# A change to a kernel

A Trainium2 kernel in Tile. Each change is traced through the code before it is run; then its result is given, and at the end why.

## The inputs

From the reference program:

~~~python
D_MODEL = 1024
BATCH = 1
SEQ = 256
DEPTH = 2
HEAD_DIM = 64
ATTN_HEADS = 8
ATTN_WIDTH = ATTN_HEADS * HEAD_DIM
GLA_HEADS = 4
GLA_DK = 64
GLA_DV = 128
GLA_K_WIDTH = GLA_HEADS * GLA_DK
GLA_V_WIDTH = GLA_HEADS * GLA_DV
GLA_GATE_RANK = 16
GLA_TAU = 16.0
GLA_CHUNK = 64
MIX_WIDTH = ATTN_WIDTH + GLA_V_WIDTH
IN_WIDTH = 3 * ATTN_WIDTH + 2 * GLA_K_WIDTH + 2 * GLA_V_WIDTH + GLA_GATE_RANK
D_FF = -(-8 * D_MODEL // (3 * 256)) * 256
ROPE_THETA = 500000.0
ROPE_DIM = HEAD_DIM // 4
DILATED_PATTERNS = ((128, 1), (512, 4), (2048, 16))
N_PATTERNS = len(DILATED_PATTERNS)
N_KEYS = DILATED_PATTERNS[0][0] // DILATED_PATTERNS[0][1] + 1
Q_BLOCK = 128
RMS_EPS = 1e-6
F32 = jnp.float32
DEPTH_2 = 1
N_HEADS_FOX = 8
N_HEADS_MOBA = 8
FOX_WIDTH = N_HEADS_FOX * HEAD_DIM
MOBA_WIDTH = N_HEADS_MOBA * HEAD_DIM
MIX_WIDTH_2 = FOX_WIDTH + MOBA_WIDTH
IN_WIDTH_2 = 3 * FOX_WIDTH + 3 * MOBA_WIDTH + N_HEADS_FOX
MOBA_BLOCK = 256
MOBA_TOPK = 3
MOBA_Q_CHUNK = 64
TOP_K = 4
def setup_inputs(seed=0):
    out = dict(first_inputs(seed))
    for name, value in second_inputs(seed + 1).items():
        if name != "x":
            out[name + "_2"] = value
    return out
def setup_inputs(seed=0):
    import zlib
    import numpy as np
    out = dict(_drawn_inputs(seed))
    spreads = {}
    factors = {'b_ada_2': 4.525,
     'g_pre_mix_2': 6.004,
     'g_post_mix_2': 5.861,
     'b_forget_2': 8.0,
     'rel_bias_2': 3.91,
     'g_pre_ffn_2': 2.726,
     'g_post_ffn_2': 8.0,
     'b_router_2': 6.478,
     'b_gate_up_2': 8.0,
     'b_down_2': 52.876}
    for name, (base, spread) in spreads.items():
        noise = np.random.default_rng([zlib.crc32(name.encode()), seed]).standard_normal(out[name].shape)
        drawn = base * np.exp(spread * noise) if base else spread * noise
        out[name] = jnp.asarray(drawn.astype(out[name].dtype))
    for name, factor in factors.items():
        out[name] = (out[name] * factor).astype(out[name].dtype)
    return out
~~~

## The kernel

This version passes the check below. Parts that the changes do not touch are left out, as marked.

~~~python
import math
from contextlib import ExitStack, contextmanager
import numpy as np
import concourse.bass as bass
import concourse.tile as tile
from concourse import mybir
F32 = mybir.dt.float32
BF16 = mybir.dt.bfloat16
F32R = mybir.dt.float32r
I32 = mybir.dt.int32
U32 = mybir.dt.uint32
AF = mybir.ActivationFunctionType
ALU = mybir.AluOpType
AX = mybir.AxisListType
PSUM = bass.MemoryType.PSUM
DRAM = bass.MemoryType.DRAM
P = 128
T = 256
D = 1024
KC = D // P
DFF = 2816
NF = DFF // P
NE = 32
# ... lines 24 to 26 left out
AHEAD = 2
# ... lines 28 to 33 left out
C_IOTA = P
def constants():
    c = np.zeros((P, NCST), np.float32)
    p = np.arange(P)
    half = 8
# ... lines 39 to 44 left out
    mult = ((dist >= 0) & (dist <= 128)).astype(np.int64)
# ... lines 46 to 62 left out
        same = (u // n) == (t // n)
        right = (t % n >= n // 2)[0]
        msk[:, P + i * 64:P + (i + 1) * 64] = (same & (u % n < n // 2))[:, right]
    idio = np.zeros((P, 2 * P), np.float32)
    idio[p, p] = 1.0
# ... lines 68 to 79 left out
def kernel_body(ctx, tc, I, out, stop=None, dbg=None):
    nc = tc.nc
    V, S, G, TE = nc.vector, nc.scalar, nc.gpsimd, nc.tensor
    cpool = ctx.enter_context(tc.tile_pool(name="cpool", bufs=1))
    xpool = ctx.enter_context(tc.tile_pool(name="xpool", bufs=1))
# ... lines 85 to 91 left out
    def nm(s):
        uid[0] += 1
        return f"{s}_{uid[0]}"
    def ps():
        return psum.tile([P, 512], F32, tag="ps", name=nm("ps"))
# ... lines 97 to 102 left out
    idio = cpool.tile([P, 2 * P], F32, name="idio")
# ... lines 104 to 107 left out
    gate = cpool.tile([P, 2, NE], F32, name="gate")
    posm = cpool.tile([P, 2, NE], F32, name="posm")
# ... lines 110 to 117 left out
        G.tensor_scalar(out=r[:, :n], in0=ss, scalar1=1.0 / width, scalar2=EPS, op0=ALU.mult, op1=ALU.add)
        G.tensor_tensor(out=r[:, :n], in0=r[:, :n], in1=mhalf[:, :n], op=ALU.pow)
        return r
    def square_sum(src, dst, scale=1.0):
        S.activation(jpool.tile([P, 512], BF16, tag="junk", name=nm("junk"))[:, :src.shape[1]], src, AF.Square, scale=scale, accum_out=dst)
    def rstd_row(halves, junk=None):
# ... lines 124 to 129 left out
        G.tensor_scalar(out=r[:, :1], in0=ss[:, 0:1], scalar1=ss[:, 1:2], scalar2=EPS, op0=ALU.add, op1=ALU.add)
        G.tensor_tensor(out=r[:, :1], in0=r[:, :1], in1=mhalf[:, :1], op=ALU.pow)
        return r
    def gain(row, queue=nc.scalar):
        g = npool.tile([P, D], F32, tag="gain", name=nm("gain"), bufs=3)
        queue.dma_start(g, row.partition_broadcast(P))
        return g
    def halves(a):
        return [a[:, i * 512:(i + 1) * 512] for i in range(2)]
# ... lines 139 to 158 left out
        def h(self, kc, tok=slice(0, T)):
            return self.hi[kc // 4][:, kc % 4, tok]
        def l(self, kc, tok=slice(0, T)):
# ... lines 162 to 173 left out
    def toks(t):
        return slice(t * P, (t + 1) * P)
# ... lines 176 to 201 left out
        TE.matmul(o, lhsT=ah, rhs=bh, start=first, stop=False)
        TE.matmul(o, lhsT=al, rhs=bh, start=False, stop=False)
        TE.matmul(o, lhsT=ah, rhs=bl, start=False, stop=last)
# ... lines 205 to 220 left out
    def mm_tok(o, x, piece, k0, nk, ks, t):
        wh, wl = piece.split()
        for k in range(2):
            kc = k0 + k
            sl = slice(k * 512, (k + 1) * 512)
            mm3(o, x.h(kc, toks(t)), x.l(kc, toks(t)), wh[:, sl], wl[:, sl], kc == ks[0], kc == ks[1])
    def mm_feat(o, x, piece):
        wh, wl = piece.split()
        for kc in range(KC):
            sl = slice(kc * P, (kc + 1) * P)
            mm3(o, wh[:, sl], wl[:, sl], x.h(kc), x.l(kc), kc == 0, kc == KC - 1)
    def side(todo, n=1):
        for _ in range(n):
            if todo:
                todo.pop(0)()
    def gemm_tok(w, c0, x, todo):
        o = [ps(), ps()]
        for i, p in enumerate(load_tok(w, c0, 0) + load_tok(w, c0, 4)):
            for t in range(2):
                mm_tok(o[t], x, p, 2 * i, KC, (0, KC - 1), t)
            side(todo)
        return o
    class First:
# ... lines 244 to 261 left out
        def run(self, x, stores, late, done):
# ... lines 263 to 269 left out
            for t in range(2):
                o = [ps(), ps()]
                for b, pieces in zip(o, self.pieces):
                    for i, p in enumerate(pieces):
                        mm_tok(b, x, p, 2 * i, KC, (0, KC - 1), t)
# ... lines 275 to 281 left out
    def gemm_feat(w, c0, x, evac, todo):
        for i in range(2):
            for j, p in enumerate(load_feat(w, c0 + 256 * i)):
                o = ps()[:, :T]
# ... lines 286 to 288 left out
    class Out:
# ... lines 290 to 292 left out
        def load(self, g):
            return [(half, 4 * g + 2 * i, p) for half in range(2) for i, p in enumerate(load_tok(self.w, half * 512, 4 * g))]
        def front(self, x, todo):
            self.banks = [[ps(), ps()] for _ in range(2)]
            for half, k0, p in self.load(0):
                for t in range(2):
                    mm_tok(self.banks[t][half], x, p, k0, KC, (0, KC - 1), t)
                side(todo)
            self.back = self.load(1)
        def rear(self, x, t, ready=None):
            for i, (half, k0, p) in enumerate(self.back):
                mm_tok(self.banks[t][half], x, p, k0, KC, (0, KC - 1), t)
                if i == 1 and ready is not None:
                    ready()
    def attention(qT, kbd, v1, bias, dst):
        sa, sb, sc = [], [], []
        for u in range(4):
# ... lines 310 to 312 left out
            def scores(t=t, h0=h0, nk=nk, st=st):
                s = st["s"] = mix.tile([P, 4, T], F32, tag="s", name=nm("s"), bufs=2)
                for pr in range(2):
                    q = ps()
                    qv = q[:, :2 * nk].rearrange("p (a k) -> p a k", a=2)
                    blk = h0 // 2 + pr
                    TE.matmul(qv, lhsT=qT[:, blk, toks(t)], rhs=kbd[:, blk, :, :nk], start=True, stop=True)
                    V.tensor_tensor(out=s[:, 2 * pr:2 * pr + 2, :nk], in0=qv, in1=bias(t, h0 + 2 * pr, 2), op=ALU.add)
# ... lines 321 to 326 left out
            def transposes(t=t, st=st):
                s = st["s"]
                pT = st["pT"] = mix.tile([P, 2, 4, P], F32, tag="pT", name=nm("pT"), bufs=2)
                for kt in range(t + 1):
                    q = ps()
                    for j in range(4):
                        TE.transpose(q[:, j * P:(j + 1) * P], s[:, j, kt * P:(kt + 1) * P], ident)
                    (V.tensor_copy if kt else S.copy)(pT[:, kt].rearrange("p a b -> p (a b)"), q)
            def values(t=t, h0=h0, st=st):
                o = ps()
                ov = o[:, :4 * 65].rearrange("p (a d) -> p a d", a=4)
                for j in range(4):
                    for kt in range(t + 1):
                        TE.matmul(ov[:, j, :], lhsT=st["pT"][:, kt, j, :], rhs=v1[:, kt, h0 + j, :], start=kt == 0, stop=kt == t)
                rec = small(4, "rec")
                V.reciprocal(rec, ov[:, :, 64])
                V.tensor_tensor(out=dst[:, t, h0 * 64:(h0 + 4) * 64].rearrange("p (a d) -> p a d", a=4), in0=ov[:, :, :64],
                                in1=rec.unsqueeze(2).to_broadcast([P, 4, 64]), op=ALU.mult)
# ... lines 345 to 348 left out
    def qk_transpose(src, t, dst, diag, scale):
        q = ps()
        for b in range(4):
            TE.transpose(q[:, b * P:(b + 1) * P], src[:, b * P:(b + 1) * P], ident)
        qv = q.rearrange("p (b k) -> p b k", b=4)
        if diag:
            for a in range(2):
                rows = slice(64 * a, 64 * a + 64)
                (V.tensor_copy if a else S.copy)(dst[rows, :, a, toks(t)], qv[rows])
        else:
            S.activation(dst[:, :, toks(t)], qv, AF.Copy, scale=scale)
    def rope(src, t):
# ... lines 361 to 365 left out
        V.tensor_tensor(out=a, in0=v, in1=cs[:, 0:8].unsqueeze(1).unsqueeze(1).to_broadcast(ab), op=ALU.mult)
        V.tensor_tensor(out=b, in0=v, in1=cs[:, 8:16].unsqueeze(1).unsqueeze(1).to_broadcast(ab), op=ALU.mult)
        V.tensor_tensor(out=v[:, :, 0, :], in0=a[:, :, 0, :], in1=b[:, :, 1, :], op=ALU.subtract)
        V.tensor_tensor(out=v[:, :, 1, :], in0=a[:, :, 1, :], in1=b[:, :, 0, :], op=ALU.add)
    def log_sigmoid(dst, z, shape, post):
        e = mix.tile(shape, F32, tag="pT", name=nm("lse"), bufs=2)
        V.scalar_tensor_tensor(e, z, -1.0, z, ALU.mult, ALU.min)
        S.activation(e, e, AF.Exp)
        S.activation(e, e, AF.Ln, bias=1.0)
# ... lines 375 to 377 left out
    def ada_step():
        g, half = divmod(ada["at"], 2)
        i = g % 6
        ada["at"] += 1
        if i + half == 0:
            ada["m"] = npool.tile([P, 512], F32, tag="mod", name=nm("modm"))
            ada["c"] = npool.tile([P, 24], F32, tag="modc", name=nm("modc"))
            ada["b"] = npool.tile([24, P], F32, tag="modb", name=nm("modb"))
            nc.sync.dma_start(ada["b"], I["b_ada"].rearrange("o (a f) -> (o a) f", f=P)[4 * g:4 * g + 24])
        m, col, row = ada["m"], ada["c"], ada["b"]
        r = wtile()
        nc.sync.dma_start(r.rearrange("p (k f) -> p k f", k=4), I["w_ada"][half * 512:(half + 1) * 512, g * 512:(g + 1) * 512].rearrange("(k p) f -> p k f", p=P))
        for k in range(4):
            w, c = r[:, k * 512:(k + 1) * 512], cond[:, 4 * half + k:4 * half + k + 1]
            if half + k:
                V.scalar_tensor_tensor(m, w, c, m, ALU.mult, ALU.add)
            else:
                V.tensor_scalar(out=m, in0=w, scalar1=c, scalar2=None, op0=ALU.mult)
        if half:
            q = ps()
            for j in range(4):
                TE.matmul(q[:, 4 * j:4 * j + 4], lhsT=m[:, j * P:(j + 1) * P], rhs=mhalf, start=True, stop=True)
            V.tensor_scalar_mul(col[:, 4 * i:4 * i + 4], q[:, 0:16].rearrange("p (a b) -> p a b", b=4)[:, :, 0], -2.0)
            if i == 5:
                q = ps()
                TE.transpose(q[0:24, :P], col, ident)
                V.tensor_tensor(out=row, in0=row, in1=q[0:24, :P], op=ALU.add)
                nc.scalar.dma_start(modd.rearrange("a (b f) -> (a b) f", f=P)[4 * g - 20:4 * g + 4], row)
    def mod_row(part, tag="xn", bufs=3):
        g = npool.tile([P, D], F32, tag=tag, name=nm("mod"), bufs=bufs)
        nc.scalar.dma_start(g, modd[part].partition_broadcast(P))
        return g
    def mixer1(lay, x, start, late, done, ready, gains):
        w = I["w_in"][lay]
        todo = []
        def tile_(shape, tag, bufs=1, dtype=F32):
            return mix.tile(shape, dtype, tag=tag, name=nm(tag), bufs=bufs)
        def f32r(tag, bufs=1, n=1024):
# ... lines 416 to 421 left out
        G.memset(kbd, 0.0)
        def rotated(o, t):
            a = tile_([P, 512], "s", 2)
            S.copy(a, o)
# ... lines 426 to 430 left out
        todo.append(start.run(x, [lambda: (f32r("big", 4), f32r("big", 4))] * 2 + [lambda: (f32r("pT", 2), f32r("pT", 2)), lambda: (f32r("A"), f32r("sr"))], late, first))
# ... lines 432 to 435 left out
        G.memset(v1[:, :, :, 64:65], 1.0)
        att = tile_([P, 2, 512], "att")
        def bias(t, h0, n):
            b = cst[:, C_DIL + (P if t == 0 else 0):C_DIL + T]
            return b.unsqueeze(1).to_broadcast([P, n, (t + 1) * P])
# ... lines 441 to 443 left out
        for t in range(2):
            S.copy(v1[:, t, :, :64], o[t].rearrange("p (a d) -> p a d", a=8))
        low = ps()[:, :T]
# ... lines 447 to 449 left out
        S.copy(lowT, low)
        G.memset(lowT[32:33, :], 1.0)
        G.memset(wg, 0.0)
# ... lines 453 to 456 left out
        def gates():
            z = tile_([P, 512], "pT", 2)
            q = ps()
            for t in range(2):
                TE.matmul(q[:, t * T:(t + 1) * T], lhsT=lowT[:, toks(t)], rhs=wg, start=True, stop=True)
            S.copy(z, q)
            log_sigmoid(z, z, [P, 512], 1.0 / 16.0)
            zv = z.rearrange("p (a b) -> p a b", a=2)
            S.copy(gh, zv)
# ... lines 466 to 469 left out
        G.memset(qbd, 0.0)
        def evac_gqk(b, o):
            if b < 2:
                for a in range(2):
                    rows = slice(64 * a, 64 * a + 64)
# ... lines 475 to 478 left out
        E = [[tile_([P, 8 * P], "big", 4) for _ in range(2)] for _ in range(2)]
        def decays(pr, t):
            for half in range(2):
                q = ps()
                c0 = t * P + half * 512
                TE.matmul(q, lhsT=gh[:, t, toks(pr)], rhs=wlev[:, c0:c0 + 512], start=True, stop=False)
                TE.matmul(q, lhsT=gl[:, t, toks(pr)], rhs=wlev[:, c0:c0 + 512], start=False, stop=True)
                S.activation(E[pr][t][:, half * 512:(half + 1) * 512], q, AF.Exp)
        if lay == 0:
            mskf = tile_([P, P + 7 * 64], "A")
            nc.scalar.dma_start(mskf, I["msk"])
            G.tensor_copy(msk, mskf)
        A = tile_([P, 2, 4, P], "A")
        X = tile_([P, 4, P], "X")
        G.memset(A, 0.0)
        kx = [None, None]
        def level(pr, t, i):
            Av = A[:, t, 2 * pr:2 * pr + 2, :]
            qs, ks = qbd[:, pr, t], kT[:, pr, toks(t)]
            if i < 0:
                q = ps()[:, :T]
                TE.matmul(q, lhsT=ks, rhs=qs, start=True, stop=True)
                V.copy_predicated(Av, msk[:, :P].unsqueeze(1).to_broadcast([P, 2, P]), q.rearrange("p (a k) -> p a k", a=2))
# ... lines 502 to 505 left out
            half = [P, 2, P // n, n // 2]
            e = E[pr][t][:, (1 - t + i) * P:(2 - t + i) * P]
            qt = tile_(half, "qt", 4)
            kt = tile_([P, P], "kt", 4)
            G.tensor_tensor(out=qt, in0=right(qs), in1=right(e.unsqueeze(1)).to_broadcast(half), op=ALU.mult)
            V.tensor_tensor(out=kt, in0=ks, in1=e, op=ALU.mult)
            q = ps()[:, :P]
            TE.matmul(q, lhsT=kt, rhs=qt.rearrange("p a b n -> p (a b n)"), start=True, stop=True)
            ms = msk[:, P + i * 64:P + (i + 1) * 64].rearrange("p (b n) -> p b n", n=n // 2)
            V.copy_predicated(right(Av), ms.unsqueeze(1).to_broadcast(half), q.rearrange("p (a b n) -> p a b n", a=2, n=n // 2))
        def cross(pr, t):
            if t == 0:
                kx[pr] = tile_([P, P], "kx", 2)
                V.tensor_tensor(out=kx[pr], in0=kT[:, pr, toks(0)], in1=E[pr][0][:, 0:P], op=ALU.mult)
            else:
                qx = tile_([P, 2, P], "qx", 1)
                e = E[pr][1][:, 7 * P:8 * P]
                G.tensor_tensor(out=qx, in0=qbd[:, pr, 1], in1=e.unsqueeze(1).to_broadcast([P, 2, P]), op=ALU.mult)
                qv = ps()[:, :T].rearrange("p (a k) -> p a k", a=2)
                TE.matmul(qv, lhsT=kx[pr], rhs=qx, start=True, stop=True)
                S.copy(X[:, 2 * pr:2 * pr + 2, :], qv)
# ... lines 527 to 532 left out
        def att_out(t):
# ... lines 534 to 536 left out
            V.scalar_tensor_tensor(att[:, t, :], att[:, t, :], r[:, 0:1], gmix[:, :512], ALU.mult, ALU.mult)
        def att_fill(t):
# ... lines 539 to 542 left out
            m.fill(att[:, t, :], (0,), toks(t))
# ... lines 544 to 546 left out
        for t in range(2):
            S.copy(gv[:, t, :], o[t])
# ... lines 549 to 552 left out
        for t in range(2):
            S.activation(sr[:, t, :], o[t], AF.Silu)
            V.tensor_tensor(out=sr[:, t, :], in0=sr[:, t, :], in1=gmix[:, 512:], op=ALU.mult)
        go = [tile_([P, 512], tag) for tag in ("gh", "gl")]
        def gla_out(t):
            q = ps()
            ov = q.rearrange("p (a d) -> p a d", a=4)
            for hd in range(4):
                if t == 1:
                    TE.matmul(ov[:, hd, :], lhsT=X[:, hd, :], rhs=gv[:, 0, toks(hd)], start=True, stop=False)
                TE.matmul(ov[:, hd, :], lhsT=A[:, t, hd, :], rhs=gv[:, t, toks(hd)], start=t == 0, stop=True)
# ... lines 564 to 567 left out
            for hd in range(4):
                V.scalar_tensor_tensor(go[t][:, toks(hd)], ov[:, hd, :], r[:, hd:hd + 1], sr[:, t, toks(hd)], ALU.mult, ALU.mult)
        def gla_fill(t):
            if t == 0:
                for part in (m.hi, m.lo):
                    part.append(tile_([P, 4, T], "pT", 2, F32R))
            m.fill(go[t], (1,), toks(t))
# ... lines 575 to 585 left out
    def ffn1(lay, x, start, late, done, ready):
        ah = ffn.tile([P, NF, T], F32R, tag="ah", name=nm("ah"))
        al = ffn.tile([P, NF, T], F32R, tag="al", name=nm("al"))
        def store():
            return [ffn.tile([P, 1024], F32R, tag="store", name=nm("store"), bufs=8) for _ in range(2)]
        def sg_tile():
            return ffn.tile([P, 512], F32, tag="sg", name=nm("sg"), bufs=2)
        def first(t, g, u):
            a = sg_tile()
            S.activation(a, g, AF.Silu)
            V.tensor_tensor(out=a, in0=a, in1=u, op=ALU.mult)
            return lambda: Split([ah[:, 0:4, :]], [al[:, 0:4, :]]).fill(a, (0,), toks(t))
        then = start.run(x, [store] * 4, late, first)
        for b in range(2, NF // 2):
            ws = [load_feat(I[name][lay], b * 256) for name in ("w_gate", "w_up")]
            for j in range(2):
                q = ps()
                for which in range(2):
                    mm_feat(q[:, which * T:(which + 1) * T], x, ws[which][j])
# ... lines 605 to 607 left out
                V.tensor_tensor(out=a, in0=a, in1=q[:, T:], op=ALU.mult)
                S.copy(ah[:, f, :], a)
                G.tensor_tensor(out=al[:, f, :], in0=a, in1=ah[:, f, :].bitcast(F32), op=ALU.subtract)
# ... lines 611 to 613 left out
        res = [[ps(), ps()], [ps(), ps()]]
        def mm_down(f, p, t, last=None):
# ... lines 616 to 618 left out
            for half in range(2):
                sl = slice(half * 512, (half + 1) * 512)
                mm3(res[t][half], ah[:, f, toks(t)], al[:, f, toks(t)], wh[:, sl], wl[:, sl], f == 0, last)
        pieces = []
        for b in range(NF // 2):
            r = wtile()
            nc.sync.dma_start(r.rearrange("p (k f) -> p k f", k=2), I["w_down"][lay][b * 256:(b + 1) * 256, :].rearrange("(k p) f -> p k f", p=P))
            for k in range(2):
                f = 2 * b + k
                pieces.append(Piece(r[:, k * D:(k + 1) * D], store if NF - 8 <= f < NF - 4 else None))
# ... lines 629 to 644 left out
    with ExitStack() as cx:
        jpool = cx.enter_context(tc.tile_pool(name="jpool", bufs=1))
        npool = cx.enter_context(tc.tile_pool(name="npool", bufs=1))
        wsp = cx.enter_context(tc.tile_pool(name="wsp", bufs=4))
        def xT():
            return Split(two(xpool.tile([P, KC, T], F32R, tag="xh", name=nm("xh"))), two(xpool.tile([P, KC, T], F32R, tag="xl", name=nm("xl"))))
        gpre = first_gain = gain(I["mix_pre_norm"][0], nc.sync)
# ... lines 652 to 658 left out
        cst = npool.tile([P, NCST], F32, name="cst")
        msk = npool.tile([P, P + 7 * 64], mybir.dt.uint8, name="msk")
        wlev = npool.tile([P, 9 * P], F32R, tag="wlev", name="wlev")
        cond = npool.tile([P, KC], F32, name="cond")
        def early():
            r = wtile()
            nc.scalar.dma_start(r[:, :9 * P], I["lev"])
            S.copy(wlev, r[:, :9 * P])
            rb = mix.tile([P, 8], F32, tag="kx", name="rb", bufs=2)
            G.memset(rb, 1.0)
            nc.gpsimd.dma_start(rb[0:NE, :], I["rel_bias"])
            oh = mix.tile([P, 384], F32, tag="X", name="oh")
            nc.gpsimd.dma_start(oh, I["oh"])
            q = ps()
            TE.matmul(q[0:8, :384], lhsT=rb, rhs=oh, start=True, stop=True)
            rv = mix.tile([8, 384], F32, tag="gkT", name="rv")
            V.tensor_copy(rv, q[0:8, :384])
            nc.gpsimd.dma_start(toep.rearrange("p a m -> a p m"), rv.unsqueeze(1).to_broadcast([8, P, 384]))
            S.activation(cond, cond, AF.Silu)
        def finish(gpost, gpre, shift, nxt):
            def done(t, banks):
                post_norm(t, banks, gpost())
                xn = normed(t, gpre(), shift=shift() if shift else None)
                return lambda: nxt.fill(xn, (0, 1), toks(t))
# ... lines 683 to 687 left out
        x.fill(xn0, (0, 1), toks(0))
# ... lines 689 to 693 left out
        late = lambda: x.fill(xn1, (0, 1), toks(1))
        for lay in range(2):
            g = {}
            def late_mix(late=late, lay=lay, g=g):
                late()
                queue = nc.scalar if lay else nc.sync
                g["mix"] = gain(I["gmix"][lay], queue)
                g["post"] = gain(I["mix_post_norm"][lay], queue)
                g["pre"] = gain(I["ffn_pre_norm"][lay], queue)
            nxt = xT()
            done = finish(lambda g=g: g["post"], lambda g=g: g["pre"], None, nxt)
            with tc.tile_pool(name="mix", bufs=1, side="right", reuse_waits="tile") as mix:
# ... lines 706 to 710 left out
            def late_ffn(late=late, lay=lay, g=g):
                late()
                g["post"] = gain(I["ffn_post_norm"][lay])
                if lay == 0:
                    g["pre"] = gain(I["mix_pre_norm"][1])
                else:
                    g["pre"] = gain(I["g_pre_mix"][0])
                    V.scalar_tensor_tensor(g["pre"], mod_row(1), 1.0, g["pre"], ALU.add, ALU.mult)
                    g["shift"] = mod_row(0, "gain", 3)
            nxt = xT()
            done = finish(lambda g=g: g["post"], lambda g=g: g["pre"], (lambda g=g: g["shift"]) if lay else None, nxt)
            with tc.tile_pool(name="ffn", bufs=1, side="right", reuse_waits="tile") as ffn:
# ... lines 723 to 726 left out
        def mixer2(x, start, late, done):
# ... lines 728 to 735 left out
            kbd_a, kbd_b = [tile_([P, 4, 2, T], "kbd", 2) for _ in range(2)]
            v1_a, v1_b = [tile_([P, 2, 8, 65], "v1", 2) for _ in range(2)]
            keep = [f32r("s", 2), f32r("s", 2), f32r("pT", 2), f32r("pT", 2)]
            mb = tile_([P, 8, T], "mb")
            fT, one, cum = [tile_([8, T], tag) for tag in ("fT", "one", "cum")]
            qT_a, qT_b = [tile_([P, 4, T], "qT", 2) for _ in range(2)]
            keep += [f32r("fb0", pool=mixb), f32r("att", pool=mixb), f32r("fb1", n=2048, pool=mixb)]
            g["router"] = npool.tile([P, KC * NE + NE + P], F32, tag="mod", name="rc")
            for v1, kbd in ((v1_a, kbd_a), (v1_b, kbd_b)):
                G.memset(v1[:, :, :, 64:65], 1.0)
                G.memset(kbd, 0.0)
            def first(t, a, b):
                for v1, o in ((v1_a, a), (v1_b, b)):
                    S.copy(v1[:, t, :, :64], o.rearrange("p (a d) -> p a d", a=8))
            start.run(x, [lambda: keep[0:2], lambda: keep[2:4], lambda: keep[4:6], lambda: (keep[6][:, :1024], keep[6][:, 1024:])], late, first)
            f = ps()[:, :T]
# ... lines 752 to 759 left out
            def forget():
                log_sigmoid(fT, fT, [8, T], -1.0)
                G.memset(one, 1.0)
                V.tensor_tensor_scan(cum, one, fT, 0.0, ALU.mult, ALU.add)
                nc.scalar.dma_start(cumd, cum)
                nc.scalar.dma_start(fb1, cumd.partition_broadcast(P))
                G.tensor_tensor(out=fb0, in0=fb1[:, :, :P], in1=cst[:, C_CAU + P:C_CAU + T].unsqueeze(1).to_broadcast([P, 8, P]), op=ALU.add)
                G.tensor_tensor(out=fb1, in0=fb1, in1=cst[:, C_CAU:C_CAU + T].unsqueeze(1).to_broadcast([P, 8, T]), op=ALU.add)
            todo.append(forget)
            att = [out_([P, 2, 512], "att"), npool.tile([P, 2, 512], F32, tag="xn", name="att_b", bufs=3)]
# ... lines 770 to 775 left out
            def evac_k(kbd):
                def run(b, o):
                    for a in range(2):
                        rows = slice(64 * a, 64 * a + 64)
                        (V.tensor_copy if a else S.copy)(kbd[rows, b, a, :], o[rows])
# ... lines 781 to 792 left out
            for t in range(2):
                m.fill(att[0][:, t, :], (0,), toks(t))
# ... lines 795 to 797 left out
            todo += [lambda: (bc[0](), bb[2](), ba[3]()), lambda: (bc[2](), bb[1]()), lambda: (bc[1](), bb[3]()), lambda: (bc[3](), m.fill(att[1][:, 0, :], (1,), toks(0)))]
# ... lines 799 to 801 left out
            def rear():
                end.rear(m, 0)
                m.fill(att[1][:, 1, :], (1,), toks(1))
# ... lines 805 to 818 left out
        def late_mix(late=late):
            late()
            g["post"] = gain(I["g_post_mix"][0])
            V.tensor_tensor(out=g["post"], in0=g["post"], in1=mod_row(2), op=ALU.mult)
            g["pre"] = gain(I["g_pre_ffn"][0])
            V.scalar_tensor_tensor(g["pre"], mod_row(4), 1.0, g["pre"], ALU.add, ALU.mult)
            g["shift"] = mod_row(3, "gain", 3)
            gf = npool.tile([P, 2 * 8], F32, tag="gf", name="gf")
            nc.sync.dma_start(gf[:, 0:8], I["g_post_ffn"].rearrange("o (p c) -> (o p) c", c=8))
            nc.scalar.dma_start(gf[:, 8:16], modd[5:6].rearrange("o (p c) -> (o p) c", c=8))
            G.tensor_tensor(out=gf[:, 0:8], in0=gf[:, 0:8], in1=gf[:, 8:16], op=ALU.mult)
            nc.scalar.dma_start(lastd.rearrange("o (p c) -> (o p) c", c=8), gf[:, 0:8])
            rc = g["router"]
            nc.scalar.dma_start(rc[:, :KC * NE].rearrange("p (k e) -> p k e", k=KC), I["w_router"].rearrange("(k p) e -> p k e", p=P))
            nc.scalar.dma_start(rc[:, KC * NE:KC * NE + NE], I["b_router"][0].partition_broadcast(P))
            nc.scalar.dma_start(rc[:, KC * NE + NE:], I["tri"])
        xm = xpool.tile([P, 2, D], F32, tag="xh", name="xm")
        xf = xpool.tile([P, KC, T], F32, tag="xl", name="xf")
        def done(t, banks):
            post_norm(t, banks, g["post"])
            if stop == "mix2":
                return lambda: None
            normed(t, g["pre"], dst=xm[:, t, :], shift=g["shift"])
            def rest():
                for c in range(0, KC, 4):
                    q = ps()
                    for j in range(4):
                        TE.transpose(q[:, j * P:(j + 1) * P], xm[:, t, (c + j) * P:(c + j + 1) * P], ident)
                    (V.tensor_copy if c else S.copy)(xf[:, c:c + 4, toks(t)], q.rearrange("p (a b) -> p a b", a=4))
            return rest
        iot = idio[:, C_IOTA:C_IOTA + NE]
        def route(t):
            if t == 0:
                rw = g["rw"] = npool.tile([P, 512], F32, tag="xn", name="rw", bufs=3)
                G.memset(rw[:, :P], 1.0)
            rw, rc = g["rw"], g["router"]
            wr, br = rc[:, :KC * NE].rearrange("p (k e) -> p k e", k=KC), rc[:, KC * NE:KC * NE + NE]
            sel, lg, ex = (rw[:, P + NE * (3 * t + i):P + NE * (3 * t + i + 1)] for i in range(3))
            q = ps()
            for kc in range(KC):
                TE.matmul(q[:, :NE], lhsT=xf[:, kc, t * P:(t + 1) * P], rhs=wr[:, kc, :], start=kc == 0, stop=kc == KC - 1)
            V.tensor_tensor(out=lg, in0=q[:, :NE], in1=br, op=ALU.add)
            top = spool.tile([P, 8], F32, tag="top", name=nm("top"), bufs=2)
            V.max(top, lg)
            ntop = spool.tile([P, 1], F32, tag="ntop", name=nm("ntop"), bufs=2)
            V.tensor_scalar_mul(ntop, top[:, 0:1], -1.0)
            eg = spool.tile([P, 4], F32, tag="eg", name=nm("eg"), bufs=2)
            se = spool.tile([P, 1], F32, tag="se", name=nm("se"), bufs=2)
            S.activation(eg, top[:, 0:4], AF.Exp, bias=ntop[:, 0:1], accum_out=se)
            S.activation(ex, lg, AF.Exp, bias=ntop[:, 0:1])
            ix = spool.tile([P, 8], U32, tag="ix", name=nm("ix"), bufs=2)
            V.max_index(ix, top, lg)
            ixf = spool.tile([P, 8], F32, tag="ixf", name=nm("ixf"), bufs=2)
            V.tensor_scalar_add(ixf, ix, 1.0)
            V.tensor_scalar(out=sel, in0=iot, scalar1=ixf[:, 0:1], scalar2=None, op0=ALU.is_equal)
            for j in range(1, 4):
                V.scalar_tensor_tensor(sel, iot, ixf[:, j:j + 1], sel, ALU.is_equal, ALU.add)
            V.reciprocal(se, se)
            V.scalar_tensor_tensor(gate[:, t, :], ex, se[:, 0:1], sel, ALU.mult, ALU.mult)
        def onehot(dst, slot0, pm, g=None):
            V.tensor_scalar(out=dst, in0=idio[:, C_IOTA + slot0:C_IOTA + slot0 + dst.shape[1]], scalar1=pm, scalar2=g, op0=ALU.is_equal,
                            op1=ALU.bypass if g is None else ALU.mult)
# ... lines 881 to 892 stand in the diff
            sel = [rw[:, P + 3 * NE * i:P + 3 * NE * i + NE] for i in range(2)]
            q = ps()
            TE.matmul(q[:, :NE], lhsT=tri, rhs=sel[t], start=True, stop=t == 0)
            if t:
                TE.matmul(q[:, :NE], lhsT=ones, rhs=sel[0], start=False, stop=True)
            V.scalar_tensor_tensor(posm[:, t, :], q[:, :NE], 1.0, sel[t], ALU.add, ALU.mult)
            if t:
                q = ps()
                for i in range(2):
                    TE.matmul(q[:, :NE], lhsT=ones, rhs=sel[i], start=i == 0, stop=i == 1)
                V.tensor_copy(cnt[:, :NE], q[:, :NE])
# ... lines 904 to 911 stand in the diff
        with tc.tile_pool(name="mix", bufs=1, side="right", reuse_waits="tile") as mix:
            rear = mixer2(x, starts[4], late_mix, done)
        ring2 = ctx.enter_context(tc.tile_pool(name="ring2", bufs=1, side="right", reuse_waits="tile"))
        turn = [0]
        def etile():
            i = RING2[turn[0] % len(RING2)]
            turn[0] += 1
            if i < 0:
                return wtile()
            return (ring2 if i < 8 else ring3 if i < 14 else ring4).tile([P, 2048], F32, tag=f"w{i}", name=nm("w2"))
        class Expert:
            def __init__(self, up, down, split=False):
                self.up, self.down, self.ws, self.wd, self.split = up, down, [], [], split
            def load(self, n):
                for _ in range(n):
                    r = etile()
                    if len(self.ws) < KC:
                        nc.sync.dma_start(r, self.up(len(self.ws)))
                        self.ws.append(r)
                    else:
                        k = len(self.wd)
                        if self.split and k == KC // 2 - 1:
                            for i in range(2):
                                nc.sync.dma_start(r[:, i * D:(i + 1) * D], self.down(k)[i * P:(i + 1) * P])
                        else:
                            nc.sync.dma_start(r.rearrange("p (k f) -> p k f", k=2), self.down(k).rearrange("(k p) f -> p k f", p=P))
                        self.wd.append(r)
            def rest(self):
                self.load(KC + KC // 2 - len(self.ws) - len(self.wd))
        def expert(e):
            return Expert(lambda kc: I["w_gate_up"][e, kc * P:(kc + 1) * P, :], lambda b: I["w_down_2"][e, b * 256:(b + 1) * 256, :], e == NE - 1)
        first = expert(0)
        first.load(EARLY)
        rear()
        if stop == "mix2":
            return dump(h)
    with ExitStack() as cx:
        mo = cx.enter_context(tc.tile_pool(name="mo", bufs=2, reuse_waits="tile"))
        bhi = mo.tile([P, 512], F32R, name="bhi", bufs=1)
        blo = mo.tile([P, 512], F32R, name="blo", bufs=1)
        mo2 = cx.enter_context(tc.tile_pool(name="mo2", bufs=2, reuse_waits="tile"))
        ball = mo2.tile([P, 512], F32, tag="g", name="ball", bufs=1)
        for q in range(4):
            nc.sync.dma_start(ball[NE * q:NE * q + NE, :], I["b_gate_up"][:, 512 * q:512 * q + 512])
        acc = xpool.tile([P, 2, D], F32, tag="xl", name="acc")
        G.memset(acc, 0.0)
        S.copy(bhi, ball)
        V.tensor_sub(blo, ball, bhi.bitcast(F32))
        ring4 = cx.enter_context(tc.tile_pool(name="ring4", bufs=1, reuse_waits="tile"))
        ring3 = cx.enter_context(tc.tile_pool(name="ring3", bufs=1, reuse_waits="tile"))
        def g1(banks, xt, ws, kcs):
            for kc in kcs:
                for b in range(2):
                    for a in range(2):
                        c0 = b * D + a * 512
                        TE.matmul(banks[b][64 * a:64 * a + 64, :], lhsT=xt[:, kc, :], rhs=ws[kc][:, c0:c0 + 512], start=kc == 0, stop=kc == KC - 1)
        def bias(banks, e):
            pick = mo.tile([P, 4, 64], F32R, tag="pick", name=nm("pick"), bufs=1)
            G.tensor_copy(pick, ident.rearrange("p (q e) -> p q e", q=4)[:, :, e:e + 1].to_broadcast([P, 4, 64]))
            for part in (bhi, blo):
                for b in range(2):
                    TE.matmul(banks[b], lhsT=pick[:, 2 * b:2 * b + 2, :].rearrange("p a n -> p (a n)"), rhs=part, start=False, stop=False)
        def act(a, banks):
# ... lines 975 to 978 left out
            V.tensor_tensor(out=a, in0=a, in1=gl, op=ALU.mult)
            V.scalar_tensor_tensor(a, ln, 1.0, a, ALU.add, ALU.mult)
        def g2(a, wd, y, row):
            q = ps()
            for j in range(4):
                TE.transpose(q[:, j * P:(j + 1) * P], a[:, j * P:(j + 1) * P], ident)
            aT = mo2.tile([P, 4, P], F32, tag="aT", name=nm("aT"), bufs=1)
            S.copy(aT.rearrange("p a b -> p (a b)"), q)
            qs = [ps(), ps()]
            for f in range(KC):
                for b, q in enumerate(qs):
                    c0 = (f % 2) * D + b * 512
                    TE.matmul(q[64 * b:64 * b + 64, :], lhsT=aT[:, f % 4, 64 * (f // 4):64 * (f // 4) + 64], rhs=wd[f // 2][:, c0:c0 + 512], start=f == 0, stop=f == KC - 1)
            S.copy(y[row:row + 64, 0:512], qs[0][0:64, :])
            V.tensor_copy(y[row:row + 64, 512:1024], qs[1][64:128, :])
        def turned(pT, pg):
            n = pg.shape[2]
            q = ps()
            for t in range(2):
                TE.transpose(q[0:n, t * P:(t + 1) * P], pg[:, t, :], ident)
            S.copy(pT[0:n, :], q[0:n, :T])
        def combine(pT, y):
            for t in range(2):
                for a, b in zip(halves(acc[:, t, :]), halves(y)):
                    q = ps()
                    TE.matmul(q, lhsT=pT[:, toks(t)], rhs=b, start=True, stop=True)
                    V.tensor_tensor(out=a, in0=a, in1=q, op=ALU.add)
        def carry(banks, again=False):
            for t in range(2):
                for a, q in zip(halves(acc[:, t, :]), banks[t]):
                    if again:
                        TE.matmul(q, lhsT=ident, rhs=a, start=False, stop=True)
                    TE.matmul(q, lhsT=ident, rhs=a, start=True, stop=False)
        def extra_xt(slot0, pm):
            pos = mo.tile([P, 2, 32], F32, tag="opos", name=nm("opos"), bufs=1)
            for t in range(2):
                onehot(pos[:, t, :], slot0, pm(t))
            xt = mo2.tile([P, KC, 32], F32, tag="aT", name=nm("oxt"), bufs=1)
            q = ps()
            for kc in range(KC):
                for t in range(2):
                    TE.matmul(q[:, 32 * kc:32 * kc + 32], lhsT=xm[:, t, kc * P:(kc + 1) * P], rhs=pos[:, t, :], start=t == 0, stop=t == 1)
            S.copy(xt.rearrange("p k n -> p (k n)"), q[:, :KC * 32])
            return xt
        def extra_in(a, xt, sel, ws):
            banks = [ps()[:, :256] for _ in range(2)]
            for k, part in enumerate((bhi, blo)):
                for b in range(2):
                    for i in range(4):
                        TE.matmul(banks[b][32 * i:32 * i + 32, :], lhsT=sel(2 * b + i // 2).to_broadcast([P, 32]),
                                  rhs=part[:, 256 * (i % 2):256 * (i % 2) + 256].bitcast(F32), start=k == 0, stop=False)
            for kc in range(KC):
                for b in range(2):
                    for i in range(4):
# ... lines 1033 to 1067 stand in the diff
        dense.close()
        psum = ctx.enter_context(tc.tile_pool(name="psum2", bufs=4, space=PSUM))
        first.rest()
        nxt = begin(0, first)
        y = pg = last = None
        for e in range(NE):
            j = e % 2
# ... lines 1075 to 1083 stand in the diff
            a = mo2.tile([P, 512], F32, tag="g", name=nm("g"), bufs=1)
            act(a, banks)
            ne = spool.tile([1, 1], I32, tag="ne", name=nm("ne"), bufs=2)
            G.tensor_copy(ne, cnt[0:1, e:e + 1])
            n = nc.values_load(ne[0:1, 0:1], engines=[mybir.EngineType.PE, mybir.EngineType.Activation, mybir.EngineType.DVE],
                               min_val=0, max_val=T)
            more = [mo2.tile([P, 256], F32, tag="og", name=nm("og"), bufs=2) for _ in range(2)]
# ... lines 1091 to 1115 stand in the diff
                onehot(pg[:, t, rows], 0, posm[:, t, e:e + 1], gate[:, t, e:e + 1])
            if j:
                pT = mo2.tile([P, T], F32, tag="pT", name=nm("pT"), bufs=1)
                turned(pT, pg)
            if e + 1 == NE:
                fin = [[psum.tile([P, 512], F32, tag="g1", name=nm("fin")) for _ in range(2)] for _ in range(2)]
                carry(fin)
            g2(a, w.wd, y, 64 * j)
            with tc.If(n > 64):
                extra_out(more[0], 64, pm, gt, w.wd)
                with tc.If(n > 96):
                    extra_out(more[1], 96, pm, gt, w.wd)
                if e + 1 == NE:
                    carry(fin, True)
            if e + 1 < NE:
                nxt = begin(e + 1, nw)
            if j:
                last = pT, y
        cmax = spool.tile([1, 1], I32, tag="ne", name="cmax", bufs=2)
        V.tensor_copy(cmax, cnt[0:1, NE:NE + 1])
        most = nc.values_load(cmax[0:1, 0:1], min_val=0, max_val=T)
        with tc.If(most > 128):
            both = mo2.tile([P, 2, 8, NE], F32, tag="g", name="both", bufs=1)
            now, then = both[:, 0], both[:, 1]
            V.tensor_scalar_add(now[:, 0:2, :], posm, -128.0)
            V.tensor_copy(now[:, 2:4, :], gate)
            V.tensor_copy(now[:, 4:8, :], ident.rearrange("p (q e) -> p q e", q=4))
            with tc.For_i(0, NE, 1) as ei:
                w = Expert(lambda kc: I["w_gate_up"][bass.ds(ei, 1), kc * P:(kc + 1) * P, :].rearrange("o p f -> (o p) f"),
                           lambda b: I["w_down_2"][bass.ds(ei, 1), b * 256:(b + 1) * 256, :].rearrange("o p f -> (o p) f"))
                w.rest()
                for c in range(4):
                    a1 = mo2.tile([P, 256], F32, tag="og", name=nm("og"), bufs=2)
                    extra_in(a1, extra_xt(32 * c, lambda t: now[:, t, 0:1]), lambda q: now[:, 4 + q, 0:1], w.ws)
                    extra_out(a1, 32 * c, lambda t: now[:, t, 0:1], lambda t: now[:, 2 + t, 0:1], w.wd)
                V.tensor_copy(then[:, :, :NE - 1], now[:, :, 1:])
                V.tensor_copy(now[:, :, :NE - 1], then[:, :, :NE - 1])
            carry(fin, True)
        r = []
        for t in range(2):
            for q, a in zip(fin[t], halves(last[1])):
                TE.matmul(q, lhsT=last[0][:, toks(t)], rhs=a, start=False, stop=True)
            r.append(rstd_row(fin[t], lambda: mo2.tile([P, 512], F32, tag="g", name=nm("junk"), bufs=1)))
            for a, q, g in zip(halves(acc[:, t, :]), fin[t], halves(gp2)):
                V.tensor_tensor(out=a, in0=q, in1=g, op=ALU.mult)
        for t in range(2):
            for a, b, o in zip(halves(acc[:, t, :]), halves(h[:, t, :]), halves(out[t * P:(t + 1) * P, :])):
                V.scalar_tensor_tensor(b, a, r[t][:, 0:1], b, ALU.mult, ALU.add)
                nc.sync.dma_start(o, b)
def layout(inputs):
    a = {k: np.ascontiguousarray(v) for k, v in inputs.items()}
    return {
        "x": a["x"][0], **constants(), "c": a["c_2"][0].reshape(KC, P).T,
# ... lines 1169 to 1175 left out
        "w_gate_up": a["w_gate_up_2"][0], "b_gate_up": a["b_gate_up_2"][0], "w_down_2": a["w_down_2"][0], "b_down": a["b_down_2"][0],
    }
_OUTS = [((T, D), "float32")]
def kernel(**inputs):
# ... lines 1180 to 1187 left out
    out = nc.dram_tensor("out_0_dram", (T, D), F32, kind="ExternalOutput").ap()
# ... lines 1189 to 1192 left out
    return r.results[0]["out_0_dram"].reshape(1, T, D)
~~~

## The check

Each version is built for the chip and then run in the instruction-level simulator with its race detector on. The run must end, and the outputs must be finite and agree with the reference within bounds. A version can fail by a data race, a semaphore race, a deadlock, NaN or inf, wrong values, a read of memory that it has not written, or a refusal by the build. The simulator fills memory that was never written with NaN and refuses most reads of bytes that still belong to an earlier tile. Tile gives a tile its slot at its first write; tiles of one tag take their slots in the order in which the code first writes them, while other ready work may be reordered; a deadlock over slots is found when the kernel is built. The race detector takes semaphore waits and drains, with what follows from them, as order. Queue order serves between TensorE's matmuls and transposes, except in the row-tile case below; on another engine it does not order a compute instruction's write after an earlier compute instruction's read, whatever the distance. It also counts as data races, when nothing orders them, two engines on one PSUM bank and 32-partition quadrant, reads included; two matmuls from different row tiles of one tiling mode into one bank and quadrant; and two Pool instructions in which different Q7 cores both read or both write the same 16 partitions, the cores being counted from each operand's start partition. A wait on an engine's compute instruction covers its earlier compute instructions. Most reads of SBUF or PSUM bytes last written under another tensor's name are refused, padding included.

## Change 1, to the kernel above

~~~diff
--- before.py
+++ after.py
@@ -881,12 +881,12 @@
         def spread(pos, e, ts=(0, 1)):
             for j in range(2):
                 for t in ts:
-                    onehot(pos[:, t, 64 * j:64 * j + 64], 0, posm[:, t, e + j:e + j + 1])
+                    onehot(pos[:, t, 96 * j:96 * j + 96], 0, posm[:, t, e + j:e + j + 1])
         def pick_up(banks, pos, ts=(0, 1)):
             for kc in range(KC):
                 for t in ts:
-                    TE.matmul(banks[kc // 4][:, P * (kc % 4):P * (kc % 4) + P], lhsT=xm[:, t, kc * P:(kc + 1) * P], rhs=pos[:, t, :],
-                              start=kc % 4 + t == 0, stop=kc % 4 + t == 4)
+                    TE.matmul(banks[kc // 2][:, 192 * (kc % 2):192 * (kc % 2) + 192], lhsT=xm[:, t, kc * P:(kc + 1) * P], rhs=pos[:, t, :],
+                              start=kc % 2 + t == 0, stop=kc % 2 + t == 2)
         def slots(t):
             rw, tri = g["rw"], g["router"][:, KC * NE + NE:]
             ones = rw[:, :P]
@@ -904,8 +904,8 @@
                 V.tensor_reduce(out=cnt[:, NE:NE + 1], in_=q[:, :NE], axis=AX.X, op=ALU.max)
         def gather(t):
             if t == 0:
-                g["pos"] = npool.tile([P, 2, P], F32, tag="gain", name="pos", bufs=3)
-                g["xt"] = [ps() for _ in range(2)]
+                g["pos"] = npool.tile([P, 2, 192], F32, tag="gain", name="pos", bufs=3)
+                g["xt"] = [ps() for _ in range(4)]
             spread(g["pos"], 0, (t,))
             pick_up(g["xt"], g["pos"], (t,))
         mixb = cx.enter_context(tc.tile_pool(name="mixb", bufs=1))
@@ -1033,35 +1033,45 @@
                         c0 = b * D + 256 * i
                         TE.matmul(banks[b][32 * i:32 * i + 32, :], lhsT=xt[:, kc, :], rhs=ws[kc][:, c0:c0 + 256], start=False, stop=kc == KC - 1)
             act(a, banks)
+        def combine4(pT, y):
+            for t in range(2):
+                for half, a in enumerate(halves(acc[:, t, :])):
+                    q = ps()
+                    for i in range(2):
+                        r = slice(64 * half + 32 * i, 64 * half + 32 * i + 32)
+                        TE.matmul(q[:, 256 * i:256 * i + 256], lhsT=pT[r, toks(t)], rhs=y[r, :], start=True, stop=True)
+                    V.tensor_tensor(out=a, in0=a, in1=q, op=ALU.add)
+        def copies4(v):
+            return v.unsqueeze(1).to_broadcast([P, 4, 32])
         def extra_out(a, slot0, pm, gt, wd):
-            pg = mo.tile([P, 2, 32], F32, tag="opos", name=nm("opg"), bufs=1)
+            pg = mo.tile([P, 2, P], F32, tag="opg", name=nm("opg"), bufs=1)
             for t in range(2):
-                onehot(pg[:, t, :], slot0, pm(t), gt(t))
+                V.tensor_scalar(out=pg[:, t, :].rearrange("p (a b) -> p a b", a=4), in0=copies4(idio[:, C_IOTA + slot0:C_IOTA + slot0 + 32]),
+                                scalar1=pm(t), scalar2=gt(t), op0=ALU.is_equal, op1=ALU.mult)
             q = ps()
             for j in range(2):
                 TE.transpose(q[:, j * P:(j + 1) * P], a[:, j * P:(j + 1) * P], ident)
             aT = mo2.tile([P, 2, P], F32, tag="aT", name=nm("oaT"), bufs=1)
             S.copy(aT.rearrange("p a b -> p (a b)"), q[:, :256])
-            oT = mo2.tile([32, T], F32, tag="oT", name=nm("oT"), bufs=1)
+            oT = mo2.tile([P, T], F32, tag="oT", name=nm("oT"), bufs=1)
             turned(oT, pg)
             q = ps()[:, :256]
             for f in range(KC):
                 for i in range(4):
                     c0 = (f % 2) * D + 256 * i
                     TE.matmul(q[32 * i:32 * i + 32, :], lhsT=aT[:, f % 2, 32 * (f // 2):32 * (f // 2) + 32], rhs=wd[f // 2][:, c0:c0 + 256], start=f == 0, stop=f == KC - 1)
-            oy = mo2.tile([32, D], F32, tag="oy", name=nm("oy"), bufs=1)
-            for i in range(4):
-                S.copy(oy[:, 256 * i:256 * i + 256], q[32 * i:32 * i + 32, :])
-            combine(oT, oy)
+            oy = mo2.tile([P, 256], F32, tag="oy", name=nm("oy"), bufs=1)
+            S.copy(oy, q)
+            combine4(oT, oy)
         def gathered(banks):
-            xt = mo.tile([P, KC, P], F32, tag="xt", name=nm("xt"), bufs=1)
+            xt = mo.tile([P, KC, 192], F32, tag="xt", name=nm("xt"), bufs=1)
             for i, q in enumerate(banks):
-                (V.tensor_copy if i else S.copy)(xt[:, 4 * i:4 * i + 4, :].rearrange("p a b -> p (a b)"), q)
+                (V.tensor_copy if i % 2 else S.copy)(xt[:, 2 * i:2 * i + 2, :].rearrange("p a b -> p (a b)"), q[:, :384])
             return xt
         def begin(e, w):
             banks = [psum.tile([P, 512], F32, tag="g1", name=nm("g1")) for _ in range(2)]
-            xe = xt[:, :, 64 * (e % 2):64 * (e % 2) + 64]
-            g1(banks, xe, w.ws, range(AHEAD))
+            xe = xt[:, :, 96 * (e % 2):96 * (e % 2) + 96]
+            g1(banks, xe[:, :, 0:64], w.ws, range(AHEAD))
             bias(banks, e)
             return w, banks, xe
         xt = gathered(g["xt"])
@@ -1075,9 +1085,9 @@
             rows = slice(64 * j, 64 * j + 64)
             w, banks, xe = nxt
             if j and e + 1 < NE:
-                pos = mo2.tile([P, 2, P], F32, tag="pos", name=nm("pos"), bufs=1)
+                pos = mo2.tile([P, 2, 192], F32, tag="pos", name=nm("pos"), bufs=1)
                 spread(pos, e + 1)
-            g1(banks, xe, w.ws, range(AHEAD, KC))
+            g1(banks, xe[:, :, 0:64], w.ws, range(AHEAD, KC))
             if e + 1 < NE:
                 nw = expert(e + 1)
                 nw.rest()
@@ -1091,25 +1101,29 @@
             pm, gt = (lambda t: posm[:, t, e:e + 1]), (lambda t: gate[:, t, e:e + 1])
             sel = lambda q: ident[:, NE * q + e:NE * q + e + 1]
             with tc.If(n > 64):
-                extra_in(more[0], extra_xt(64, pm), sel, w.ws)
+                extra_in(more[0], xe[:, :, 64:96], sel, w.ws)
                 with tc.If(n > 96):
                     extra_in(more[1], extra_xt(96, pm), sel, w.ws)
             if e + 1 == NE:
                 gp2 = mo.tile([P, D], F32, tag="xt", name="gp2", bufs=1)
                 nc.scalar.dma_start(gp2, lastd[0].partition_broadcast(P))
             elif j:
-                banks = [ps() for _ in range(2)]
+                banks = [ps() for _ in range(4)]
                 pick_up(banks, pos)
                 xt = gathered(banks)
             if j == 0:
                 if last is not None:
                     combine(*last)
                 if e == NE // 2:
-                    gT = mo2.tile([NE, T], F32, tag="oT", name="gT", bufs=1)
-                    bd = mo2.tile([NE, D], F32, tag="oy", name="bd", bufs=1)
-                    nc.scalar.dma_start(bd, I["b_down"])
-                    turned(gT, gate)
-                    combine(gT, bd)
+                    g4 = mo.tile([P, 2, P], F32, tag="opg", name="g4", bufs=1)
+                    gT = mo2.tile([P, T], F32, tag="oT", name="gT", bufs=1)
+                    bd = mo2.tile([P, 256], F32, tag="oy", name="bd", bufs=1)
+                    for i in range(4):
+                        nc.scalar.dma_start(bd[32 * i:32 * i + 32, :], I["b_down"][:, 256 * i:256 * i + 256])
+                    for t in range(2):
+                        G.tensor_copy(g4[:, t, :].rearrange("p (a b) -> p a b", a=4), copies4(gate[:, t, :]))
+                    turned(gT, g4)
+                    combine4(gT, bd)
                 y = mo.tile([P, D], F32, tag="y", name=nm("y"), bufs=1)
                 pg = mo2.tile([P, 2, P], F32, tag="pg", name=nm("pg"), bufs=1)
             for t in range(2):
~~~

### Trace

1. The hunks in order.
- `spread` writes 96 one-hot columns per expert; `pick_up` uses `banks[kc // 2]`, columns `192 * (kc % 2)`, new start/stop flags.
- `gather`: `pos` (tag "gain") becomes [P, 2, 192]; `g["xt"]` holds 4 "ps" tiles.
- New `combine4` (32-row matmuls into one `q`) and `copies4`; `extra_out` uses new tag "opg" [P, 2, 128], `oT` [P, 256], `oy` [P, 256]; `gathered` makes `xt` [P, 8, 192]; `begin` slices 96 columns and passes 64 to `g1`.
- Loop head: `pos` [P, 2, 192]; `g1` gets `xe[:, :, 0:64]`.
- Loop body: `extra_in(more[0], xe[:, :, 64:96], ...)`; 4 "ps" tiles for the pick-up; the `b_down` block at e == 16 uses `g4`, `gT`, `bd`, a Pool copy and `combine4`.

2. `spread`. `onehot` reads `idio[:, 128:224]` for a width of 96, inside 256 columns. `extra_xt(96, ...)` already reads 224:256, so those columns are iota. j = 0 writes 0:96 and j = 1 writes 96:192, which fills `pos[:, t, :]` before the matmul reads it.

3. `pick_up` flags, loop form `ts=(0, 1)`. Bank 0: (kc 0, t 0) start, columns 0:192; (0, 1) adds; (1, 0) no start, columns 192:384; (1, 1) stop, since 1 + 1 == 2. Does the second group add onto stale data? The Trainium skill, PSUM — Partial Sum Buffer, states that the first-flagged matmul clears the written bits of the whole bank on the quadrants it writes, and that an unflagged one overwrites where the bit is clear. The output spans 128 partitions, so (1, 0) overwrites and (1, 1) adds. kc 6 and 7 do the same in bank 3. In `gather`, t = 0 starts at kc 0, 2, 4, 6 and overwrites at odd kc; t = 1 has no start and adds. 384 fp32 columns fit one bank. The flags are right.

4. `gathered`. Bank i gives `xt[:, 2i:2i+2, :]`, 2 × 192 = 384 values, read from `q[:, :384]`, all written. Banks 0 and 2 go to ScalarE, 1 and 3 to VectorE, so no bank is read by two engines. Expert j reads columns 96j to 96j + 96 of each kc, matching `spread`.

5. "ps" slots. In the expert loop the pool is `psum2` with `bufs=4`. The four pick-up tiles are written in order 0 to 3 and released by `gathered`, which needs the single "xt" slot. The old `xt` is read by `g1` and now by `extra_in` in the `If` block, both placed before the pick-up; `extra_in` takes two "ps" tiles, with `extra_xt` one more, and releases them inside the block. No cycle shows there. In `gather`, four tiles stay live from `gather(0)` until `xt = gathered(g["xt"])`. The `bufs` of the first PSUM pool and the calls between `gather(0)` and `gather(1)` are left out, so this count cannot be formed.

6. `gp2` shares tag "xt" at e = 31. It is placed after the `If` that reads `xe`, so its DMA waits for the release of `xt`. The tag grows from 4096 to 8 × 192 × 4 = 6144 bytes per partition.

7. SBUF growth per partition: "xt" +2048, "pos" +512, "opg" +1024 new, "oy" 4096 down to 1024, so −3072; "oT" stays at 1024; "gain" is sized by [P, D]. The net is +512 bytes. The total cannot be formed from the printed lines.

8. `extra_out` values. `pg[p, t, 32a + s]` is the gate where the position equals iota at `slot0 + s`, four copies. `turned` has n = 128 and transposes each `pg[:, t, :]` into `q[0:128, ...]`, so `oT[32a + s, token]` is written in full. `q[32i:32i+32, :256]` holds output columns 256i to 256i + 256 for the 32 slots, and `S.copy(oy, q)` keeps that layout. In `combine4`, half 0 uses r = 0:32 and 32:64 for columns 0:256 and 256:512; half 1 uses r = 64:96 and 96:128 for columns 512:768 and 768:1024. The arithmetic matches. The second `start=True` clears bits only, and the data in columns 0:256 stays readable.

9. The `b_down` block. `bd[32i + e, :]` takes `b_down[e, 256i:256i+256]`, four DMAs that fill all 128 partitions. `g4` repeats the 32 gates four times. The Pool copy has both operands in SBUF from partition 0, so each Q7 core stays on its own 16 partitions. `gT[32i + e, token]` pairs with `bd` correctly. `g4` shares "opg" with tiles written inside `If` blocks, one slot, each released before the next write.

10. Neighbours on TensorE in `combine4`. Trip t = 0, half = 0:
- i = 0: `lhsT=pT[0:32, 0:128]`, `rhs=y[0:32, :]`, output `q[:, 0:256]`.
- i = 1: `lhsT=pT[32:64, 0:128]`, `rhs=y[32:64, :]`, output `q[:, 256:512]`.
Both contract over K = 32 with M = 128, one tiling mode. The Trainium skill, TensorE: Matmul & The Clock Gate, states that the row of the tile position follows the start partition of `lhsT` and `rhs`, and that matmuls in distinct row groups run at the same time. So the two are row tiles 0 and 32. Both outputs lie in one tile `q`, [P, 512] fp32, which is 2048 bytes per partition, one bank, on all four quadrants.

11. Does anything order them? They are consecutive on TensorE with no instruction between. They write disjoint columns and read the same tiles `pT` and `y`, so there is no data dependence; Tile gives two TensorE instructions in one bank queue order only, and the check does not accept queue order across row tiles. A wait of the second on another engine, such as a `bd` DMA, is not a wait on the first matmul. The Trainium skill, PSUM — Partial Sum Buffer, states that different row tiles may not access one bank together and that software must keep them apart. The old `combine(oT, oy)` used a single matmul per `q`, from partition 0. The `32 * i` output slices in `extra_out` are column tiles in different quadrants and are not affected. The pair in `combine4` is a bank conflict, and half = 1 repeats it with rows 64 and 96.

12. Is it reached? `combine4(gT, bd)` runs at `e == NE // 2` = 16, j = 0, outside any `If`, so every run meets it. An earlier expert with more than 64 tokens meets it sooner through `extra_out`.

13. Operand legality at build. Start partitions 0, 32, 64 and 96 are the allowed tile positions, `lhsT` and `rhs` start together, and N = 256 is within a bank. No printed line shows a refusal.

14. Weighing. The row-tile conflict in `combine4` follows from printed lines and occurs on every schedule. A build-time slot deadlock over four held "ps" tiles, or a lack of SBUF space, would come first but rests on lines left out. Values, coverage and flags close. The forecast is a data race on the PSUM bank of `q` in `combine4`, at e = 16 at the latest.

Verdict before the run: it fails with a data race (chance of passing: 6 in 100).

### Result

The version failed with a data race.

~~~text
PsumBankConflict: PSUM bank conflict (core 0): PE WRITE(ps_1588_8893) and the earlier PE WRITE(ps_1588_8893) both use PSUM bank 4, partitions 0-31, and nothing orders them: the earlier instruction is PE instruction #4842 and engine PE is only synchronized with PE instructions through #4841. PSUM collision: two Tensor Engine matmuls from different row tiles (stationary operands at SBUF partitions 0 and 32, tiling mode 32x128) write the same PSUM bank quadrant (partitions 0-127 and 0-127) without ordering. The PE array runs different row tiles of one tiling mode concurrently; on trn2 this is NRT error 1004 (PSUM_COLLISION) at 4 or more fp32 columns per matmul and silently wrong sums at 1-2 columns.
Prior Instruction I-8894 :  PE Matmult wait:S[Activation_49]>=609 out=[dt.float32@ps_1588_8893_set:[[512, 128], [1, 256]]] in=[dt.float32@oy_1587_8891_set:[[256, 32], [1, 256]], dt.float32@oT_1584_8853_set:[[256, 32], [1, 128]]] start_tensor_calc=True stop_tensor_calc=True tile_size=(32, 128) tile_position=(0, 0) 
Current Instruction I-8895 :  PE Matmult out=[dt.float32@ps_1588_8893_set+256:[[512, 128], [1, 256]]] in=[dt.float32@oy_1587_8891_set+8192:[[256, 32], [1, 256]], dt.float32@oT_1584_8853_set+8192:[[256, 32], [1, 128]]] start_tensor_calc=True stop_tensor_calc=True tile_size=(32, 128) tile_position=(32, 0)  update:S[PE_49]+=2
~~~

## Trying a fix

Steps 10 and 11 found it: I-8894 and I-8895 are the i = 0 and i = 1 matmuls of `combine4`, from partitions 0 and 32 into bank 4; `oT_1584` and `oy_1587` place them in `extra_out`. A repair must give each row tile its own PSUM tile.

~~~diff
--- before.py
+++ after.py
@@ -1035,11 +1035,11 @@
             act(a, banks)
         def combine4(pT, y):
-            for t in range(2):
-                for half, a in enumerate(halves(acc[:, t, :])):
-                    q = ps()
-                    for i in range(2):
-                        r = slice(64 * half + 32 * i, 64 * half + 32 * i + 32)
-                        TE.matmul(q[:, 256 * i:256 * i + 256], lhsT=pT[r, toks(t)], rhs=y[r, :], start=True, stop=True)
-                    V.tensor_tensor(out=a, in0=a, in1=q, op=ALU.add)
+            for i in range(4):
+                q = ps()
+                r = slice(32 * i, 32 * i + 32)
+                for t in range(2):
+                    TE.matmul(q[:, 256 * t:256 * t + 256], lhsT=pT[r, toks(t)], rhs=y[r, :], start=True, stop=True)
+                a = acc[:, :, 256 * i:256 * i + 256]
+                V.tensor_tensor(out=a, in0=a, in1=q.rearrange("p (a k) -> p a k", a=2), op=ALU.add)
         def copies4(v):
             return v.unsqueeze(1).to_broadcast([P, 4, 32])
~~~

Each `q` now takes both token halves from one row tile, where queue order serves; the four row tiles use four "ps" tiles, and a reused slot waits for the VectorE add that followed its matmuls. The call still takes four PSUM tiles and four adds, with no new SBUF. Output columns 256i to 256i + 256 match `oy` and `bd`. The main risk is a later fault that the early stop hid, such as in the `b_down` block. Chance of passing: 88 in 100.

The patched version passed the check.

The patched version passed, so separate tiles per row tile in `combine4` remove the reported conflict, and the run shows no later fault in the `b_down` block; it was not run on a chip. The try said that a repair must give each row tile its own PSUM tile, which is stricter than the rule: a wait between the matmuls of two row tiles would also order them. The patch cures the fault: within a call each bank takes matmuls of one row tile only, and a later use of the slot waits for the add that reads it. It adds no wait between the matmuls of two row tiles and gives up no part of the change. No other printed place shows the same slip.

## Why change 1 failed

The rule that decides the case is the one from the PSUM page cited in step 11: different row tiles of one tiling mode must not write one bank and quadrant unordered, even in disjoint columns. Before the change, `combine(oT, oy)` issued one matmul per `q`, from partition 0, so no two row tiles met in a bank.

A chip would be harmed: the message and that page give error 1004 at 4 or more fp32 columns, and these matmuls write 256; not run on a chip.

The trace in hindsight. Steps 10 and 11 decided it, and they hold. The race was met through `extra_out`, the earlier route of step 12, not at `combine4(gT, bd)`. Steps 5 and 7 rested on left-out lines; the version built and ran, which settles the four held "ps" tiles and the 512 added bytes of SBUF. Step 2 inferred the iota columns from `extra_xt(96, ...)`. The patched version differs from the failing one only in `combine4`, so in the simulator its pass bears out that inference, the flags of step 3 and the layouts of `oT`, `oy`, `gT` and `bd` in steps 8 and 9; the failing version's own placing of columns in `q` was not run to the end.

To carry over. When a change slices `lhsT` and `rhs` at different 32-partition starts, list the PSUM tile that each matmul writes. Two row tiles of one tiling mode into one bank and quadrant need separate tiles, a wait or an explicit drain, even with disjoint columns.
